# A change to a kernel

A Trainium2 kernel in raw Bass. Each change is traced through the code before it is run; then its result is given, and at the end why.

## The inputs

From the reference program:

~~~python
D_MODEL = 1024
BATCH = 1
SEQ = 256
DEPTH = 2
N_EVEN = (DEPTH + 1) // 2
N_ODD = DEPTH // 2
N_Q_HEADS = 8
N_KV_HEADS = 2
HEAD_DIM = 64
Q_GROUP = N_Q_HEADS // N_KV_HEADS
WINDOW = 128
ATTN_BLOCK = 128
ALIBI_MAX = 8.0
CONV_WIDTH_B = D_MODEL // 2
CONV_GROUPS_B = 8
CONV_K_B = 3
Q_DIM = N_Q_HEADS * HEAD_DIM
KV_DIM = N_KV_HEADS * HEAD_DIM
EVEN_IN = Q_DIM + 2 * KV_DIM + 3 * CONV_WIDTH_B
EVEN_MIX = Q_DIM + CONV_WIDTH_B
EVEN_SPLITS = (Q_DIM, Q_DIM + KV_DIM, Q_DIM + 2 * KV_DIM, Q_DIM + 2 * KV_DIM + CONV_WIDTH_B, Q_DIM + 2 * KV_DIM + 2 * CONV_WIDTH_B)
LRU_WIDTH = D_MODEL
LRU_HEADS = 8
LRU_HEAD_DIM = LRU_WIDTH // LRU_HEADS
CONV_K_C = 4
LRU_C = 8.0
D_FF = (D_MODEL * 7) // 2
N_EXPERTS = 8
TOP_K = 2
MOE_BLOCK = 128
NORM_EPS = 1e-6
NEG_INF = -1e30
MIX_WIDTH = D_MODEL
FOX_HEADS = MIX_WIDTH // (4 * HEAD_DIM)
MOBA_HEADS = MIX_WIDTH // (4 * HEAD_DIM)
RWKV_HEADS = MIX_WIDTH // (2 * HEAD_DIM)
FOX_WIDTH = FOX_HEADS * HEAD_DIM
RWKV_DECAY_LORA = 64
def setup_inputs(seed=0):
    out = dict(first_inputs(seed))
    for name, value in second_inputs(seed + 1).items():
        if name != "x":
            out[name + "_2"] = value
    return out
def setup_inputs(seed=0):
    import zlib
    import numpy as np
    out = dict(_drawn_inputs(seed))
    spreads = {}
    factors = {'hy_q_gain': 6.197,
     'hy_k_gain': 3.004,
     'rg_gate_a_b': 6.388,
     'rg_gate_x_b': 8.0,
     'ffn1_norm_2': 4.118,
     'mix_norm_2': 2.913,
     'fox_q_gain_2': 8.0,
     'fox_k_gain_2': 8.0,
     'moba_q_gain_2': 8.0,
     'moba_k_gain_2': 8.0,
     'rwkv_k_k_2': 7.026,
     'rwkv_ln_w_2': 6.002,
     'rwkv_ln_b_2': 5.882,
     'xattn_norm_2': 8.0,
     'xattn_mem_norm_2': 8.0,
     'xattn_q_gain_2': 8.0,
     'xattn_k_gain_2': 8.0,
     'ffn2_norm_2': 5.72}
    for name, (base, spread) in spreads.items():
        noise = np.random.default_rng([zlib.crc32(name.encode()), seed]).standard_normal(out[name].shape)
        drawn = base * np.exp(spread * noise) if base else spread * noise
        out[name] = __import__('jax').numpy.asarray(drawn.astype(out[name].dtype))
    for name, factor in factors.items():
        out[name] = (out[name] * factor).astype(out[name].dtype)
    return out
~~~

## The kernel

This version passes the check below. Parts that the changes do not touch are left out, as marked.

~~~python
from contextlib import ExitStack, contextmanager
import concourse.bass as bass
from concourse import mybir
F32 = mybir.dt.float32
FR = mybir.dt.float32r
I32 = mybir.dt.int32
U32 = mybir.dt.uint32
ALU = mybir.AluOpType
ACT = mybir.ActivationFunctionType
AX = mybir.AxisListType
P = 128
D = 1024
DC = D // P
S = 256
TT = S // P
HALF = 512
# ... lines 17 to 27 left out
HD = 64
RW = 64
NRW = S // RW
LEVELS = (1, 2, 4, 8, 16, 32)
# ... lines 32 to 34 left out
        self.eng, self.sem = eng, sem
# ... lines 36 to 42 left out
        for i, per in self.loops:
# ... lines 44 to 46 left out
    def next(self, name, count=1):
        self.n[name] = self.n.get(name, 0) + count
        return self.now(name)
# ... lines 50 to 65 left out
        self.at, self.used = 0, set()
    def next(self):
        s = self.at % NSLOT
        self.at += 1
        return s
# ... lines 71 to 77 left out
    out, at = [], 0
# ... lines 79 to 112 left out
SEMAPHORES = (
# ... lines 114 to 116 left out
    "bonus_psum", "tokens_psum", "gram_psum", "akv_psum", "inv_x_psum", "inv_y_psum",
# ... lines 118 to 127 left out
    "gram_ready", "inv_ready", "solved_dve", "state_ready", "y_var", "y_normed", "rwkv_ready", "out_ready",
# ... lines 129 to 136 left out
def build(nc, A, out):
    ctx = ExitStack()
    def sb(name, shape, dt=F32):
        return ctx.enter_context(nc.sbuf_tensor(name, shape, dt))
    with ctx:
        sem = {name: ctx.enter_context(nc.semaphore(name)) for name in SEMAPHORES + PASS_SEMAPHORES}
        sem_over = sem | {name: ctx.enter_context(nc.semaphore(name + "_over")) for name in PASS_SEMAPHORES}
        banks = ctx.enter_context(nc.psum_tensor("banks", [P, 8, HALF], F32))
        gu = [banks[:, i, :] for i in range(2)]
        tr = [banks[:, 2 + i, :] for i in range(2)]
        acc = [banks[:, 4 + i, :] for i in range(4)]
        sbank = [banks[:, 0:2, :], banks[:, 6:8, :]]
# ... lines 149 to 167 left out
        ident = sb("ident", [P, P])
# ... lines 169 to 174 left out
        rmask = sb("rmask", [P, 4, RW])
        lvl = sb("lvl", [P, 2, len(LEVELS), RW], mybir.dt.uint8)
# ... lines 177 to 183 left out
        epsc = sb("epsc", [P, 4])
# ... lines 185 to 200 left out
        took = sb("took", [P, 24])
# ... lines 202 to 210 left out
        def region(at, *shape, dt=None):
            n = 1
            for k in shape:
                n *= k
            v = arena[:, at:at + n]
            if dt is not None:
                v = v.bitcast(dt)
            if len(shape) == 2:
                return v.rearrange("p (a b) -> p a b", a=shape[0])
            if len(shape) == 3:
                return v.rearrange("p (a b c) -> p a b c", a=shape[0], b=shape[1])
            if len(shape) == 4:
                return v.rearrange("p (a b c d) -> p a b c d", a=shape[0], b=shape[1], c=shape[2])
            return v
        part_i, col_i = region(18432, P, dt=I32), region(18560, P, dt=I32)
        lv_a, lv_b, lv_c = (region(18688 + P * i, RW, dt=I32) for i in range(3))
        own_i = region(20352, RW, dt=I32)
        awin_i = region(19072, S, dt=I32)
        pos_i = region(19328, S, dt=I32)
        ang = region(19584, 3, S)
        z0 = region(0, 19, S)
        gcu = region(19 * S, 4, S + 2)
        cv = region(19 * S + 4 * (S + 2), 4, S)
        g_y, g_x, g_xc = region(0, DC, S), region(2048, DC, S + 3), region(4128, DC, S)
        g_r, g_i, g_t = region(6176, DC, S), region(8224, DC, S), region(10272, DC, S)
        g_m = region(12320, DC, S)
        mflat = mixT[:, :, :].rearrange("p c s -> p (c s)")
        sel, selg, *selT = (mflat[:, TT * P * i:TT * P * i + TT * P].rearrange("p (t s) -> p t s", t=TT) for i in range(4))
        gain_row = pT[:, :, :, :].rearrange("p a b s -> p (a b s)")
        ye = mflat[:, D:2 * D]
        zr, fsc, sqm = region(6144, 15, S + 1), region(10000, 6, S), region(11536, 2, 2, S)
        lora_w, lw, ra = region(12560, 3, HALF), region(14336, 4, S), region(15360, 4, S)
        q2 = xn[:, :, :].rearrange("p t d -> p (t d)").rearrange("p (c s) -> p c s", s=S)
        v2 = [sg, moba_v]
        zd, kk = mixT[:, 2:6, :], region(10000, 4, S)
        inv_q, inv_k = (a.rearrange("p a b c -> p (a b c)") for a in (hot[:, :, :, :], route[:, 1:2, :, :]))
        sdec = route[:, 0, :, :].rearrange("p a b -> p (a b)").rearrange("p (c n) -> p c n", n=NRW)
        cw, ew, ei = lw, region(5120, 4, S), region(12560, 4, S)
# ... lines 249 to 254 stand in the diff
        Xb = region(17408, 4, S)
        MQ, St = region(18432, 3, 4, 2, HD), region(21504, 3, 4, HD)
        yS = region(20480, TT, HALF)
        Tm = xn[:, 0, :].rearrange("p (u s) -> p u s", s=RW)
        Um = hT[:, 0:4, :].rearrange("p c (u s) -> p (c u) s", s=RW)
        xk, xv, xq = (mem[:, 0, :].rearrange("p (h s) -> p h s", h=4), mem[:, 1, :].rearrange("p (t n) -> p t n", t=TT),
                      region(4096, 4, S))
        sqb = [sc[:, i, :, :].rearrange("p a b -> p (a b)") for i in range(2)]
        rtb = [pT[:, i, :, :].rearrange("p a b -> p (a b)") for i in range(2)]
        def col(name, i=0):
            return pv1[:, V1[name][0] + i:V1[name][0] + i + 1]
# ... lines 266 to 271 left out
        def split_views(load, *flat):
# ... lines 273 to 276 left out
            return ([flat[0][:, 0:DC * width].rearrange("p (q o m) -> p q o m", o=1, m=m).to_broadcast(
# ... lines 278 to 314 left out
        def _(sp):
            w = Turns(sp, sem)
            slots = Slots()
            def load(parts, w=w, slots=slots, what="full"):
# ... lines 319 to 322 left out
                for dst, src in parts(s):
                    sp.dma_start(dst, src).then_inc(w.sem[f"slot{s}_{what}"], 16)
# ... lines 325 to 340 left out
            def load_experts(w, slots):
                Wg, Wu, Wd = (A[n][0] for n in ("moe_w_gate", "moe_w_up", "moe_w_down"))
                def tiles(parts, early):
                    for i in range(2):
# ... lines 345 to 349 left out
                        for dst, src in parts(i)(s):
                            sp.dma_start(dst, src).then_inc(w.sem[f"slot{s}_raw"], 16)
# ... lines 352 to 416 left out
        def _(pe):
# ... lines 418 to 424 left out
            def turn(dst, src):
                return nc.tensor.transpose(dst, src, ident[0:src.shape[0], 0:src.shape[0]])
# ... lines 427 to 432 left out
            def transpose_h(split=False, src=xn):
                for t in range(TT):
                    pe.wait_ge(sem["xn_ready"], w.next("xn_ready"))
                    for cp in range(DC // 2):
                        for i in range(2):
                            c = 2 * cp + i
                            ins = turn(hbank[cp][:, i * S + t * P:i * S + t * P + P], src[:, t, c * P:c * P + P])
# ... lines 440 to 447 left out
            def begin_fill():
# ... lines 449 to 452 left out
                return gu[n % 2]
# ... lines 454 to 495 left out
            def ffn(n):
# ... lines 497 to 514 left out
                def gate_up(k, f):
# ... lines 516 to 519 left out
                    project(u, 1, f, gu[f][:, S:2 * S]).then_inc(sem["gate_up_psum"], 1)
# ... lines 521 to 551 left out
            def expert_ffn(w):
                pairs = {"gate": (DC, HALF), "up": (DC, HALF), "down": (4, D)}
                def halves(kind, *at):
                    n = pair_of(kind, *at)
                    c, width = pairs[kind]
                    return [a.rearrange("p s (c n) -> p (s c) n", c=c // 2) for a in (
                        w_up[:, 2 * (n % 3):2 * (n % 3) + 2, :], w_low[:, 2 * (n % 2):2 * (n % 2) + 2, :])]
# ... lines 559 to 796 left out
            def squares_summed(squares, bank, at):
                for a in range(squares.shape[1]):
                    for t in range(TT):
                        o = at + 4 * a + 2 * t
                        ins = mm(bank[:, o:o + 2], squares[:, a, t * P:t * P + P], blk64[:, 0:P:HD], start=True, stop=True)
                ins.then_inc(sem["sumsq_psum"], 1)
            def spread(inverse, bank):
                for a in range(2):
                    for t in range(TT):
                        for h in range(2):
                            o = 4 * a + 2 * t + h
                            ins = mm(bank[64 * h:64 * h + 64, a * S + t * P:a * S + t * P + P],
                                     inverse[:, o:o + 1].to_broadcast([P, HD]), ident[:, :], start=True, stop=True)
                ins.then_inc(sem["spread_psum"], 1)
            def mix_projections():
# ... lines 812 to 863 left out
                def lora(j):
# ... lines 865 to 869 left out
                    for p in range(4):
                        o, cs = (tr[1], acc[1])[p // 2][:, (p % 2) * S:(p % 2) * S + S], slice(p * P, p * P + P)
                        if j < 2:
                            r = slice(64 * j, 64 * j + 64)
                            ins = mm(o, lora_w[r, 0, cs], zr[r, 12, 1:S + 1], start=True, stop=True)
                        else:
                            mm(o, lora_w[:, 1, cs], zr[:, 13, 1:S + 1], start=True, stop=False)
                            ins = mm(o, lora_w[0:32, 2, cs], zr[0:32, 14, 1:S + 1], start=False, stop=True)
# ... lines 878 to 919 left out
                transpose_h(split=True, src=mem)
# ... lines 921 to 933 left out
            def rwkv():
                for n in range(4):
# ... lines 936 to 939 left out
                    for t in range(TT):
                        if n:
                            pe.wait_ge(sem["tokens_copied"], w.next("tokens_copied"))
                        for p in range(4):
                            ts = slice(t * P, t * P + P)
                            src = (zr[:, 8 + p, 1 + t * P:1 + t * P + P], Kh[:, p, ts], Bh[:, p, ts], AR[:, p, t, 0, :])[n]
                            ins = turn(tr[t][:, p * P:p * P + P], src)
                        ins.then_inc(sem["tokens_psum"], 1)
                pe.wait_ge(sem["bonus_ready"], w.next("bonus_ready"))
                for k in range(4):
                    t, pp = k // 2, k % 2
                    if k >= 2:
                        pe.wait_ge(sem["gram_ready"], w.next("gram_ready", 2))
                    bank = (gu, acc)[k % 2]
                    for p in (2 * pp, 2 * pp + 1):
                        for cc in range(2):
                            rs, ts = slice(RW * cc, RW * cc + RW), slice(t * P + RW * cc, t * P + RW * cc + RW)
                            for i, keys in enumerate((Bh, Kh)):
                                o = (p - 2 * pp) * S + i * P
# ... lines 959 to 965 stand in the diff
                def crossed(banks_, slots_):
                    for i in range(2):
                        for j in range(slots_):
                            for k, b in enumerate(banks_):
                                yield b, k, j, (i + k) % 2
                pe.wait_ge(sem["gram_ready"], w.next("gram_ready", 2))
                for q, pair in enumerate((gu, acc[2:4])):
# ... lines 973 to 986 stand in the diff
                for k in range(n):
                    for q, pair in enumerate((gu, tr)):
                        pe.wait_ge(sem["inv_ready"], w.next("inv_ready"))
                        if k == 0 and q == 1:
# ... lines 991 to 1012 stand in the diff
                    r, u = halves(c), 8 * (c // 2) + h
                    return r, u, SW[r, u, 0, :], SW[r, u, 1, :]
                def moves(c, b, h):
                    r, u, _, wk = solved(c, h)
                    d, o = halves(h), (h // 2) * P
                    if c < NRW - 1:
                        mm(b[d, o:o + HD], wk, Bt[r, c // 2, h * HD:h * HD + HD], start=True, stop=True)
                    return mm(b[d, o + HD:o + P], wk, G[r, u, 1, :], start=True, stop=True)
                def gains(c, b, h):
                    r, u, sa, _ = solved(c, h)
                    o, cs = slice((h // 2) * HD, (h // 2) * HD + HD), slice(h * HD, h * HD + HD)
                    mm(b[halves(h), o], Bt[r, c // 2, cs], sa, start=True, stop=False)
                    return mm(b[halves(h), o], Kt[r, c // 2, cs], Vt[r, c // 2, cs], start=False, stop=True)
                def own_reads(c, h):
                    r, u, sa, _ = solved(c, h)
                    o = acc[c // 2][r, h * HD:h * HD + HD]
                    mm(o, G[r, u, 1, :], sa, start=True, stop=False)
                    return mm(o, G[r, u, 3, :], Vt[r, c // 2, h * HD:h * HD + HD], start=False, stop=True)
                pe.wait_ge(sem["solved_act"], w.next("solved_act"))
                pe.wait_ge(sem["solved_dve"], w.next("solved_dve"))
                for h in range(8):
                    gains(0, acc[2], h)
                    ins = moves(1, gu[0], h)
# ... lines 1036 to 1042 left out
                for h in range(8):
                    gains(2, tr[1], h)
                    ins = moves(3, gu[1], h)
# ... lines 1046 to 1049 left out
                for c in range(1, NRW - 1):
                    pe.wait_ge(sem["state_ready"], w.next("state_ready"))
                    pe.wait_ge(sem["moves_copied"], w.next("moves_copied"))
                    for p in range(4):
                        for d in range(2):
                            ins = mm((gu[0], acc[2])[d][halves(d), p * HD:p * HD + HD], MQ[halves(d), c - 1, p, 0, :],
                                     St[halves(d), c - 1, p, :], start=True, stop=True)
# ... lines 1057 to 1062 left out
                for c in range(1, NRW):
# ... lines 1064 to 1067 left out
                    for p in range(4):
                        for d in range(2):
                            ins = mm((tr[0], gu[1])[d][halves(c), (c // 2) * S + p * HD:(c // 2) * S + p * HD + HD],
                                     MQ[halves(d), c - 1, p, 1, :], St[halves(d), c - 1, p, :], start=True, stop=True)
# ... lines 1072 to 1085 left out
        def _(act):
# ... lines 1087 to 1096 left out
            for name, src, n in flat1:
                act.dma_start(rows[V1[name][0]:V1[name][1], 0, :],
                              src.rearrange("(r k) -> r k", k=P)).then_inc(sem["rows_loaded"], 16)
            for name, src in (("qg", A["hy_q_gain"][0]), ("kg", A["hy_k_gain"][0])):
                for h in range(2):
                    act.dma_start(rows[V1[name][0]:V1[name][1], 0, h * HD:h * HD + HD],
                                  src.rearrange("(r k) -> r k", r=1)).then_inc(sem["rows_loaded"], 16)
            def square_sum(src, wait=True):
                for t in range(TT):
                    if wait:
                        act.wait_ge(sem["x_ready"], w.next("x_ready"))
                    f(xn[:, t, :], src[:, t, :], ACT.Square,
                      accum_out=ss[:, 0, t:t + 1]).then_inc(sem["act_done"], w.mark("act_done"))
                    act.wait_ge(sem["act_done"], w.now("act_done"))
                    f(ss[:, 1, t:t + 1], ss[:, 0, t:t + 1], ACT.Sqrt, scale=1.0 / D,
                      bias=epsc[:, 0:1]).then_inc(sem["rms_ready"], 1)
# ... lines 1113 to 1120 left out
            def copy_fill(n, parts, freed=None):
                act.wait_ge(sem["proj_psum"], w.next("proj_psum"))
                for j, (dst, src, fn, kw) in enumerate(parts):
                    ins = f(dst, src, fn, **kw)
# ... lines 1125 to 1128 left out
            def two(n, d0, d1, freed, fn=ACT.Copy, rows_=P):
                b = gu[n % 2]
                copy_fill(n, [(d0, b[0:rows_, 0:S], fn, {}), (d1, b[0:rows_, S:2 * S], fn, {})], freed)
            def halves(n, dst, rows_, freed):
                b = gu[n % 2]
                copy_fill(n, [(dst[0:rows_, i * P:i * P + P], b[0:rows_, i * P:i * P + P], ACT.Copy, {})
                              for i in range(2)], freed)
# ... lines 1136 to 1144 left out
            def norm_ffn(n, gain):
# ... lines 1146 to 1151 left out
                def silu(j):
                    act.wait_ge(sem["gate_up_psum"], w.next("gate_up_psum"))
                    f(sg[:, j, :], gu[j][:, 0:S], ACT.Silu).then_inc(sem["silu_ready"], 1)
# ... lines 1155 to 1172 left out
            def head_square(i, pair):
                f(sqb[i % 2].rearrange("p (a b) -> p a b", a=2), pair, ACT.Square).then_inc(sem["squares_ready"], 1)
            def head_root(i, inv):
# ... lines 1176 to 1178 left out
                f(rtb[i % 2], tr[i % 2][:, :], ACT.Sqrt, scale=inv, bias=epsc[:, 0:1]).then_inc(sem["root_ready"], 1)
# ... lines 1180 to 1193 left out
            def attention(units):
                n = len(units)
                for i in range(n + 2):
                    if i < n:
                        u, b = units[i], i % 2
                        act.wait_ge(sem["maxima_ready"], w.next("maxima_ready"))
                        src = sc[:, b, :, :] if ("slope" in u or "causal" in u) else sbank[b][:, :, 0:S]
# ... lines 1201 to 1203 left out
                        for h in range(2):
                            ins = f(sc[:, b, h, 0:nk], src[:, h, 0:nk], ACT.Exp, bias=negmx[:, b, h:h + 1],
# ... lines 1206 to 1213 left out
                    if i >= 2:
                        u, b = units[i - 2], acc[i % 2]
                        act.wait_ge(sem["attn_psum"], w.next("attn_psum"))
                        src = b[:, 0:2 * P].rearrange("p (h s) -> p h s", h=2) if u["wide"] else b[:, 0:P]
                        f(u["dst"], src, ACT.Copy).then_inc(sem["attn_copied"], 1)
# ... lines 1219 to 1225 left out
            act.dma_start(sinks[:, 0:8], A["hy_sinks"][0:1, :].to_broadcast([P, 8])).then_inc(sem["inputs_loaded"], 16)
            act.dma_start(pos_i[:, :], A["positions_2"][0:1, :].to_broadcast([P, S])).then_inc(sem["inputs_loaded"], 16)
# ... lines 1228 to 1231 left out
            for k in range(len(MIX0_LOADS)):
                s = slots.next()
                if k == 3:
                    halves(k, z0[:, 6, :], P, s)
# ... lines 1236 to 1288 left out
            for i in range(2):
                cs = slice(4 * i, 4 * i + 4)
                f(g_r[:, cs, :], g_r[:, cs, :], ACT.Exp).then_inc(sem["decay_ready"], 1)
            for i in range(2):
                cs = slice(4 * i, 4 * i + 4)
                act.wait_ge(sem["mult_sq_ready"], w.next("mult_sq_ready"))
                f(g_m[:, cs, :], g_m[:, cs, :], ACT.Sqrt, scale=-1.0).then_inc(sem["mult_ready"], 1)
            slots.at += 4
            act.dma_start(gain_row[:, :], A["norm_ffn"][1:2, :].to_broadcast([P, D])).then_inc(sem["inputs_loaded"], 16)
# ... lines 1298 to 1301 left out
            def expert_ffn(w):
# ... lines 1303 to 1310 left out
                def silu():
                    act.wait_ge(w.sem["gate_up_psum"], w.next("gate_up_psum"))
                    f(sg[:, :, :], gu[0].rearrange("p (a s) -> p a s", a=2), ACT.Silu).then_inc(w.sem["silu_ready"], 1)
# ... lines 1314 to 1381 left out
            def mix_projections():
                units = units_causal(0) + units_causal(1)
                upper = proj_upper(mix2_at, MIX2_LOADS + XKV_LOADS)
                def sums_root(i):
                    act.wait_ge(sem["sumsq_psum"], w.next("sumsq_psum"))
                    f(inv_q[:, 8 * i:8 * i + 8], tr[1][:, 8 * i:8 * i + 8], ACT.Sqrt, scale=1.0 / HD,
                      bias=epsc[:, 0:1]).then_inc(sem["root_ready"], 1)
# ... lines 1389 to 1402 left out
                def turned(i):
# ... lines 1404 to 1491 left out
                f(sqm[:, :, :, :].rearrange("p a b s -> p (a b) s"), kk[:, :, :], ACT.Square).then_inc(sem["squares_ready"], 1)
# ... lines 1493 to 1538 left out
            def rwkv():
# ... lines 1540 to 1543 left out
                for t in range(TT):
                    act.wait_ge(sem["tokens_psum"], w.next("tokens_psum"))
                    f(AA[:, 8 * t:8 * t + 8, 1, :], tr[t][:, :].rearrange("p (h d) -> p h d", h=8), ACT.Copy).then_inc(sem["tokens_copied"], 1)
# ... lines 1547 to 1550 left out
                for k in range(len(LEVELS) - 1):
                    for q in range(2):
                        act.wait_ge(sem["inv_x_psum"], w.next("inv_x_psum"))
                        f(Xb[:, 2 * q:2 * q + 2, :], banks[:, 2 * q:2 * q + 2, 0:S], ACT.Copy).then_inc(sem["inv_x_ready"], 1)
                for t in range(TT):
                    act.wait_ge(sem["solved_psum"], w.next("solved_psum"))
                    f(SW[:, 8 * t:8 * t + 4, :, :].rearrange("p u a d -> p (u a d)"), (gu, tr)[t][0], ACT.Copy).then_inc(sem["solved_act"], 1)
# ... lines 1558 to 1565 left out
                for t in range(TT):
                    act.wait_ge(sem["y_var"], w.next("y_var"))
                    f(gnst[:, 2, :], gnst[:, 1, :], ACT.Sqrt, scale=1.0 / HD, bias=epsc[:, 1:2]).then_inc(sem["y_root"], 1)
# ... lines 1569 to 1578 left out
        def _(dve):
# ... lines 1580 to 1600 left out
            def norm(src, dst=xn):
                for t in range(TT):
# ... lines 1603 to 1605 left out
                    v.tensor_scalar(dst[:, t, :], src[:, t, :], ss[:, 1, t:t + 1], None, ALU.mult).then_inc(sem["xn_ready"], 1)
# ... lines 1607 to 1630 left out
            def attention_parts(units, bank_of):
                def maxima(i):
                    u, b = units[i], i % 2
                    nk = u["nk"]
                    bank = bank_of(i)
                    src = bank[:, :, 0:nk]
                    dst = sc[:, b, :, 0:nk]
                    dve.wait_ge(sem["scores_psum"], w.next("scores_psum"))
                    if "slope" in u:
# ... lines 1640 to 1644 left out
                        src = dst
                    elif "causal" in u:
                        v.tensor_tensor(dst, src, cmask[:, None, S - nk:S].to_broadcast([P, 2, nk]), ALU.add).then_inc(sem["dve_done"], w.mark("dve_done"))
                        dve.wait_ge(sem["dve_done"], w.now("dve_done"))
                        src = dst
# ... lines 1650 to 1658 left out
                def normalise(i):
# ... lines 1660 to 1667 left out
                    v.tensor_tensor(sc[:, b, :, 0:nk], sc[:, b, :, 0:nk],
                                          rsum[:, b, :, None].to_broadcast([P, 2, nk]), ALU.mult).then_inc(sem["probs_ready"], 1)
# ... lines 1670 to 1705 left out
            def norm_ffn(n, gain, scale, first=False):
# ... lines 1707 to 1714 left out
                def hidden_rows(j):
                    dve.wait_ge(sem["silu_ready"], w.next("silu_ready"))
                    v.tensor_tensor(sg[:, j, :], sg[:, j, :], gu[j][:, S:2 * S], ALU.mult).then_inc(sem["dve_done"], w.mark("dve_done"))
# ... lines 1718 to 1777 left out
            def setup_masks(k):
                for m, (a, b) in enumerate(((part_i[:, 0:RW], own_i), (own_i, part_i[:, 0:RW]))):
# ... lines 1780 to 1787 left out
                    v.tensor_tensor(lvl[:, m, k, :], lv_a[:, :], lv_c[:, :], ALU.mult).then_inc(sem["dve_done"], w.mark("dve_done"))
# ... lines 1789 to 1857 left out
            for cs in halves_:
                dve.wait_ge(sem["decay_ready"], w.next("decay_ready"))
                v.tensor_tensor(g_m[:, cs, :], g_r[:, cs, :], g_r[:, cs, :], ALU.mult).then_inc(sem["dve_done"], w.mark("dve_done"))
# ... lines 1861 to 1864 left out
            for cs in halves_:
                dve.wait_ge(sem["mult_ready"], w.next("mult_ready"))
                v.memset(g_m[:, cs, 0:1], 1.0).then_inc(sem["dve_done"], w.mark("dve_done"))
                dve.wait_ge(sem["dve_done"], w.now("dve_done"))
                v.tensor_tensor(g_m[:, cs, :], g_m[:, cs, :], g_i[:, cs, :], ALU.mult).then_inc(sem["dve_done"], w.mark("dve_done"))
# ... lines 1870 to 1873 left out
                v.tensor_tensor(mixT[:, cs, :], g_t[:, cs, :], g_y[:, cs, :], ALU.mult).then_inc(sem["lru_ready"], 1)
# ... lines 1875 to 1916 left out
            def expert_ffn(w):
# ... lines 1918 to 1935 left out
                def chosen(mine):
                    for i in range(2):
                        dve.wait_ge(sem["chosen_h_up"], w.next("chosen_h_up"))
                        own = slice(mine * P, mine * P + P)
                        v.tensor_tensor(hT_low[:, 4 * i:4 * i + 4, own], acc[2 + i].rearrange("p (c s) -> p c s", c=4),
                                        hT_up[:, 4 * i:4 * i + 4, own].bitcast(F32), ALU.subtract).then_inc(sem["chosen_h_ready"], 1)
# ... lines 1942 to 1967 left out
                def finish():
                    for h in range(2):
                        dve.wait_ge(sem["expert_psum"], w.next("expert_psum"))
                        for t in range(TT):
                            o = x[:, t, h * HALF:h * HALF + HALF]
                            ins = v.tensor_tensor(o, o, (acc[2 + h], gu[h])[t][:, :], ALU.add)
# ... lines 1974 to 2009 left out
            for t in range(TT):
                v.memset(took[:, t:t + 1], 0.0).then_inc(sem["x_ready"], 1)
# ... lines 2012 to 2037 left out
            def mix_projections():
# ... lines 2039 to 2046 left out
                def scaled(i):
                    dve.wait_ge(sem["spread_psum"], w.next("spread_psum"))
                    pair = q2[:, 2 * i:2 * i + 2, :]
                    v.scalar_tensor_tensor(pair, pair, col2(("fqg", "fkg", "mqg", "mkg")[i]),
# ... lines 2051 to 2107 left out
                for i in range(2):
                    dve.wait_ge(sem["rope_psum"], w.next("rope_psum"))
                    q, turned = q2[:, 4 + 2 * i:6 + 2 * i, :], sqm[:, i, :, :]
                    v.tensor_tensor(turned, (tr[1], acc[1])[i].rearrange("p (a b) -> p a b", a=2),
                                    sinT[:, None, :].to_broadcast([P, 2, S]), ALU.mult)
                    v.tensor_tensor(q, q, cosT[:, None, :].to_broadcast([P, 2, S]), ALU.mult).then_inc(sem["dve_done"], w.mark("dve_done"))
                    dve.wait_ge(sem["dve_done"], w.now("dve_done"))
                    v.tensor_tensor(q, q, turned, ALU.add).then_inc(sem["rope_ready"], 1)
# ... lines 2116 to 2129 left out
                for p in range(4):
                    ins = v.tensor_scalar(kk[:, p, :], k_[:, p, :], col2("k_k", p), None, ALU.mult)
# ... lines 2132 to 2161 left out
                for i in range(2):
                    dve.wait_ge(sem["spread_psum"], w.next("spread_psum"))
                    o = kk[:, 2 * i:2 * i + 2, :]
# ... lines 2165 to 2167 left out
                v.tensor_tensor(ra[:, :, :], ra[:, :, :], kk[:, :, :], ALU.mult).then_inc(sem["dve_done"], w.mark("dve_done"))
                lower(17)
                dve.wait_ge(sem["decays_ready"], w.next("decays_ready", 2))
                v.tensor_tensor(Kh, k_, ei[:, :, :], ALU.mult).then_inc(sem["tokens_in"], w.mark("tokens_in"))
                dve.wait_ge(sem["dve_done"], w.now("dve_done"))
                v.scalar_tensor_tensor(Bh[:, :, :], ra[:, :, :], -1.0, ei[:, :, :], ALU.mult, ALU.mult).then_inc(sem["tokens_in"], w.mark("tokens_in"))
                lower(18)
                for i in range(2):
                    dve.wait_ge(sem["bonus_psum"], w.next("bonus_psum"))
                    ins = v.tensor_tensor(bon[:, 2 * i:2 * i + 2, :], acc[2 + i].rearrange("p (a b) -> p a b", a=2),
                                          v_[:, 2 * i:2 * i + 2, :], ALU.mult)
                ins.then_inc(sem["bonus_ready"], 1)
                ends = ew[:, :, :].rearrange("p a (c s) -> p a c s", s=RW)
                v.tensor_copy(sdec, ends[:, :, :, RW - 1])
                dve.wait_ge(sem["proj_copied"], w.next("proj_copied", 4))
# ... lines 2183 to 2192 stand in the diff
                                    ident[:, None, RW:P].to_broadcast([P, 2 * 8, RW]), ALU.add)
            def rwkv():
                for k in range(4):
                    t, pp = k // 2, k % 2
                    dve.wait_ge(sem["gram_psum"], w.next("gram_psum"))
                    for h in range(2):
                        u = 8 * t + 4 * pp + h
                        v.tensor_tensor(G[:, u:u + 3:2, :, :], (gu, acc)[k % 2][h].rearrange("p (a k s) -> p a k s", a=2, k=4),
                                        rmask[:, None, :, :].to_broadcast([P, 2, 4, RW]), ALU.mult).then_inc(sem["gram_ready"], 1)
                def put(M, q, m, k, src):
                    return v.copy_predicated(
                        M[:, 8 * q:8 * q + 8, :].rearrange("p (b j) s -> p b j s", b=2),
                        lvl[:, m, k:k + 1, None, :].to_broadcast([P, 2, 4, RW]), src)
                def quads(at, o):
                    return banks[:, at:at + 2, o:o + S].rearrange("p b (j s) -> p b j s", j=4)
                for q in range(2):
# ... lines 2209 to 2215 stand in the diff
                        v.tensor_copy(took[:, 2 * k + q:2 * k + q + 1], epsc[:, 0:1])
                        if k < len(LEVELS) - 1:
                            put(Tm, q, 0, k, quads(4 + 2 * q, S))
                        put(Um, q, 1, k, quads(4 + 2 * q, 0)).then_inc(sem["inv_ready"], 1)
                for t in range(TT):
                    dve.wait_ge(sem["solved_psum"], w.next("solved_psum"))
                    v.tensor_copy(SW[:, 8 * t + 4:8 * t + 8, :, :].rearrange("p u a d -> p (u a d)"),
                                  (gu, tr)[t][1]).then_inc(sem["solved_dve"], 1)
                def kept(c):
                    gain = (acc[2], acc[3], tr[1])[c][:, 0:S].rearrange("p (a d) -> p a d", a=4)
                    v.tensor_tensor(St[:, c, :, :], St[:, c - 1, :, :], gain, ALU.add).then_inc(sem["dve_done"], w.mark("dve_done"))
                    dve.wait_ge(sem["dve_done"], w.now("dve_done"))
                def moved(c):
                    dve.wait_ge(sem["chain_psum"], w.next("chain_psum"))
                    for d in range(2):
                        r = slice(64 * d, 64 * d + 64)
                        ins = v.tensor_tensor(St[r, c, :, :], St[r, c, :, :], (gu[0], acc[2])[d][r, 0:S].rearrange(
                            "p (a d) -> p a d", a=4), ALU.add)
                    ins.then_inc(sem["dve_done"], w.mark("dve_done"))
                    dve.wait_ge(sem["dve_done"], w.now("dve_done"))
                    v.tensor_tensor(St[:, c, :, :], St[:, c, :, :],
                                    sdec[:, :, c:c + 1].to_broadcast([P, 4, HD]), ALU.mult).then_inc(sem["state_ready"], w.mark("state_ready"))
                def reads(c):
                    dve.wait_ge(sem["moves_copied"], w.next("moves_copied"))
                    v.tensor_tensor(MQ[:, c - 1, :, 1, :], MQ[:, c - 1, :, 1, :],
                                    AR[:, :, c // 2, 1, RW * (c % 2):RW * (c % 2) + RW], ALU.add)
                dve.wait_ge(sem["moves_psum"], w.next("moves_psum"))
                v.tensor_tensor(St[:, 0, :, :], acc[2][:, 0:S].rearrange("p (a d) -> p a d", a=4),
                                sdec[:, :, 0:1].to_broadcast([P, 4, HD]), ALU.mult).then_inc(sem["state_ready"], w.mark("state_ready"))
# ... lines 2245 to 2257 left out
                for t in range(TT):
                    y = yS[:, t, :].rearrange("p (h d) -> p h d", h=8)
                    def head(i):
                        return gnst[:, i, :, None].to_broadcast([P, 8, HD])
                    r = slice(0 if t else RW, P)
                    for d, b in enumerate((tr[0], gu[1])):
# ... lines 2264 to 2269 left out
                    v.tensor_scalar(gnst[:, 0, :], gnst[:, 0, :], 1.0 / HD, None, ALU.mult).then_inc(sem["dve_done"], w.mark("dve_done"))
# ... lines 2271 to 2280 left out
                for t in range(TT):
                    dve.wait_ge(sem["yT_ready"], w.next("yT_ready"))
                    o, ts = mixT[:, 2:6, t * P:t * P + P], slice(t * P, t * P + P)
                    v.tensor_tensor(o, o, bon[:, :, ts], ALU.add).then_inc(sem["dve_done"], w.mark("dve_done"))
                    dve.wait_ge(sem["dve_done"], w.now("dve_done"))
                    ins = v.tensor_tensor(o, o, rg[:, :, ts], ALU.mult)
# ... lines 2287 to 2291 left out
            for name, dim in (("fqg", HD), ("mqg", HD), ("xqg", P)):
# ... lines 2293 to 2299 left out
        def _(pool):
# ... lines 2301 to 2305 left out
            g.memset(epsc[:, 0:1], EPS).then_inc(sem["pool_done"], w.mark("pool_done"))
            pool.wait_ge(sem["pool_done"], w.now("pool_done"))
            g.memset(ident[:, :], 0.0).then_inc(sem["pool_done"], w.mark("pool_done"))
# ... lines 2309 to 2317 left out
            select(ident[:, :], [[-1, P]], ALU.not_equal, 1.0, 0, 1).then_inc(sem["pool_done"], w.mark("pool_done"))
            pool.wait_ge(sem["pool_done"], w.now("pool_done"))
            g.memset(epsc[:, 1:2], GN_EPS).then_inc(sem["first_consts_ready"], 1)
# ... lines 2321 to 2336 left out
            g.memset(keep[:, :].rearrange("p (c s) -> p c s", s=RW)[:, :, 0:1], 0.0).then_inc(sem["pool_done"], w.mark("pool_done"))
# ... lines 2338 to 2345 left out
            for k in range(4):
                for rows_, base in ((P, RW), (RW, 0)):
                    select(rmask[0:rows_, k, :], [[1, RW]], ALU.is_ge if k % 2 else ALU.is_gt, 0.0, base, -1).then_inc(sem["pool_done"], w.mark("pool_done"))
# ... lines 2349 to 2358 left out
            for h in range(2):
                g.iota(own_i[RW * h:RW * h + RW, :], [[1, RW]], base=RW * h, channel_multiplier=0).then_inc(sem["pool_done"], w.mark("pool_done"))
# ... lines 2361 to 2370 left out
            def load_rows_table(i, name, at, src, n, last=P):
                full = n if last == P else n - 1
                if full:
                    pool.dma_start(rows[at:at + full, i, :], src[0:full * P].rearrange(
                        "(r k) -> r k", k=P)).then_inc(sem["rows2_loaded"], 16)
                if last != P:
                    pool.dma_start(rows[at + full:at + n, i, 0:last],
                                  src[full * P:full * P + last].rearrange("(r k) -> r k", r=1)
                                  ).then_inc(sem["rows2_loaded"], 16)
            pool.wait_ge(sem["rows_zeroed"], w.next("rows_zeroed"))
            for l in range(DEPTH2):
# ... lines 2382 to 2389 left out
                pool.dma_start(rows[V2["fb"][0]:V2["fb"][1], 1 + l, :].rearrange("o (r k) -> o r k", k=4),
                              A["fox_f_bias_2"][l:l + 1, None, :].to_broadcast([1, P // 4, 4])
                              ).then_inc(sem["rows2_loaded"], 16)
                load_rows_table(1 + l, "r_k", V2["r_k"][0], A["rwkv_r_k_2"][l].rearrange("h k -> (h k)"), 4)
                for name, key in (("fqg", "fox_q_gain_2"), ("fkg", "fox_k_gain_2"),
                                  ("mqg", "moba_q_gain_2"), ("mkg", "moba_k_gain_2")):
                    for h in range(2):
                        pool.dma_start(rows[V2[name][0]:V2[name][1], 1 + l, h * HD:h * HD + HD],
                                      A[key][l].rearrange("(r k) -> r k", r=1)).then_inc(sem["rows2_loaded"], 16)
            for l in range(DEPTH2):
                pool.wait_ge(sem["x_ready"], lora_from[l])
                for dst, src in ((lora_w[0:64, 0, :], A["rwkv_w2_2"][l]), (lora_w[64:P, 0, :], A["rwkv_a2_2"][l]),
                                 (lora_w[:, 1, :], A["rwkv_g2_2"][l, 0:P, :]), (lora_w[0:32, 2, :], A["rwkv_g2_2"][l, P:P + 32, :])):
                    pool.dma_start(dst, src).then_inc(sem["lora_loaded"], 16)
# ... lines 2404 to 2417 left out
~~~

## The check

Each version is built for the chip and then run in the instruction-level simulator with its race detector on. The run must end, and the outputs must be finite and agree with the reference within bounds. A version can fail by a data race, a semaphore race, a deadlock, NaN or inf, wrong values, a read of memory that it has not written, or a refusal by the build. The simulator fills memory that was never written with NaN and refuses most reads of bytes that still belong to an earlier tile.

## Change 1, to the kernel above

~~~diff
--- before.py
+++ after.py
@@ -249,6 +249,7 @@
         Bh, Kh = ra, sc[:, :, :, :].rearrange("p a b s -> p (a b) s")
         Bt, Kt, Vt = region(0, TT, HALF), region(1024, TT, HALF), pT[:, :, :, :].rearrange("p t b s -> p t (b s)")
         AR, bon = region(2048, 4, TT, 2, P), region(4096, 4, S)
+        AR4 = region(2048, 4, TT, 4, RW)
         rg = xn[:, 1, :].rearrange("p (c s) -> p c s", s=S)
         G = region(9216, 2 * 8, 4, RW)
         AA, SW = region(13312, 2 * 8, 2, HD), region(15360, 2 * 8, 2, HD)
@@ -959,7 +960,7 @@
                                 for h in range(2):
                                     r = slice(64 * h, 64 * h + 64)
                                     ins = mm(bank[h][rs, o:o + P], keys[r, p, ts],
-                                             AR[r, p, t, :, RW * cc:RW * cc + RW], start=True, stop=True)
+                                             AR4[r, p, t, (slice(1, 3), slice(0, 4, 3))[cc], :], start=True, stop=True)
                     ins.then_inc(sem["gram_psum"], 1)
                 def halves(c):
                     return slice(RW * (c % 2), RW * (c % 2) + RW)
@@ -973,14 +974,16 @@
                     if q == 1:
                         pe.wait_ge(sem["gram_ready"], w.next("gram_ready", 2))
                     for b, k, j, c in crossed(pair, 4):
-                        r = halves(c)
-                        ins = mm(b[r, j * RW:j * RW + RW], G[r, 8 * q + 4 * k + j, 0, :], ident[r, r],
+                        r, ro = halves(c), halves(c + 1)
+                        mm(b[r, j * RW:j * RW + RW], G[r, 8 * q + 4 * k + j, 0, :], ident[r, r],
+                           start=True, stop=True)
+                        ins = mm(b[ro, S + j * RW:S + j * RW + RW], ident[r, r], G[r, 8 * q + 4 * k + j, 0, :],
                                  start=True, stop=True)
                     ins.then_inc(sem["inv_y_psum"], 1)
                 pe.wait_ge(sem["tokens_copied"], w.next("tokens_copied", 2))
                 for b, t, h, c in crossed(tr, 8):
                     r = halves(c)
-                    ins = mm(b[r, h * HD:h * HD + HD], G[r, 8 * t + h, 2, :], Vt[r, t, h * HD:h * HD + HD],
+                    ins = mm(b[halves(c + 1), h * HD:h * HD + HD], G[r, 8 * t + h, 2, :], Vt[r, t, h * HD:h * HD + HD],
                              start=True, stop=True)
                 ins.then_inc(sem["akv_psum"], 1)
                 n = len(LEVELS) - 1
@@ -991,22 +994,22 @@
                             pe.wait_ge(sem["akv_ready"], w.next("akv_ready"))
                         for b, i, j, c in crossed(pair, 4):
                             r, u = halves(c), 8 * q + 4 * i + j
-                            ins = mm(b[r, j * RW:j * RW + RW], G[r, u, 0, :], Tm[r, u, :], start=True, stop=True)
+                            ins = mm(b[halves(c + 1), j * RW:j * RW + RW], G[r, u, 0, :], Tm[r, u, :], start=True, stop=True)
                         ins.then_inc(sem["inv_x_psum"], 1)
                     for q in range(2):
                         pe.wait_ge(sem["inv_x_ready"], w.next("inv_x_ready"))
                         for b, i, j, c in crossed(acc[2 * q:2 * q + 2], 4):
-                            r, u = halves(c), 8 * q + 4 * i + j
-                            x_ = Xb[r, 2 * q + i, j * RW:j * RW + RW]
-                            ins = mm(b[r, j * RW:j * RW + RW], x_, Um[r, u, :], start=True, stop=True)
+                            r, ro, u = halves(c), halves(c + 1), 8 * q + 4 * i + j
+                            x_ = Xb[ro, 2 * q + i, j * RW:j * RW + RW]
+                            ins = mm(b[ro, j * RW:j * RW + RW], x_, Um[ro, u, :], start=True, stop=True)
                             if k < n - 1:
-                                ins = mm(b[r, S + j * RW:S + j * RW + RW], Um[r, u, :], x_, start=True, stop=True)
+                                ins = mm(b[r, S + j * RW:S + j * RW + RW], Um[ro, u, :], x_, start=True, stop=True)
                         ins.then_inc(sem["inv_y_psum"], 1)
                 for t in range(TT):
                     pe.wait_ge(sem["inv_ready"], w.next("inv_ready"))
                     for b, i, j, c in crossed((gu, tr)[t], 4):
-                        r, u = halves(c), 8 * t + 4 * i + j
-                        ins = mm(b[r, j * P:j * P + P], Um[r, u, :], AA[r, u, :, :].rearrange("p a d -> p (a d)"),
+                        r, ro, u = halves(c), halves(c + 1), 8 * t + 4 * i + j
+                        ins = mm(b[r, j * P:j * P + P], Um[ro, u, :], AA[ro, u, :, :].rearrange("p a d -> p (a d)"),
                                  start=True, stop=True)
                     ins.then_inc(sem["solved_psum"], 1)
                 def solved(c, h):
@@ -2183,10 +2186,11 @@
                 for t in range(TT):
                     ts = slice(t * P, t * P + P)
                     v.tensor_tensor(AR[:, :, t, 1, :], r_[:, :, ts], ew[:, :, ts], ALU.mult)
-                    before = AR[:, :, t, 0, :].rearrange("p a (c s) -> p a c s", s=RW)
-                    keys = kk[:, :, ts].rearrange("p a (c s) -> p a c s", s=RW)
-                    v.tensor_tensor(before[:, :, :, 1:RW], keys[:, :, :, 1:RW], ends[:, :, 2 * t:2 * t + 2, 0:RW - 1], ALU.mult)
-                    ins = v.tensor_copy(before[:, :, :, 0], keys[:, :, :, 0])
+                keys = kk[:, :, :].rearrange("p a (c s) -> p a c s", s=RW)
+                for cc in range(2):
+                    before = AR4[:, :, :, 1 - cc, :]
+                    v.tensor_tensor(before[:, :, :, 1:RW], keys[:, :, cc:NRW:2, 1:RW], ends[:, :, cc:NRW:2, 0:RW - 1], ALU.mult)
+                    ins = v.tensor_copy(before[:, :, :, 0], keys[:, :, cc:NRW:2, 0])
                 ins.then_inc(sem["gram_in"], 1)
                 for M in (Tm, Um):
                     v.tensor_tensor(M, ident[:, None, 0:RW].to_broadcast([P, 2 * 8, RW]),
@@ -2209,7 +2213,7 @@
                     dve.wait_ge(sem["inv_y_psum"], w.next("inv_y_psum"))
                     v.tensor_copy(took[:, q:q + 1], epsc[:, 0:1])
                     put(Tm, q, 0, 0, quads(0 if q == 0 else 6, 0))
-                    put(Um, q, 1, 0, G[:, 8 * q:8 * q + 8, 0, :].rearrange("p (b j) s -> p b j s", b=2)).then_inc(sem["inv_ready"], 1)
+                    put(Um, q, 1, 0, quads(0 if q == 0 else 6, S)).then_inc(sem["inv_ready"], 1)
                 for k in range(1, len(LEVELS)):
                     for q in range(2):
                         dve.wait_ge(sem["inv_y_psum"], w.next("inv_y_psum"))
~~~

### Trace

1. The diff in order.
- Views: `AR4 = region(2048, 4, TT, 4, RW)` aliases `AR`, seen as four 64-column blocks.
- PE gram: the moving operand becomes two blocks of `AR4`, chosen by `cc`.
- PE first inverse step: one matmul still transposes `G[...,0,:]`. A new one copies `G` to the other partition half, at columns S..2S of banks 0,1 (q=0) or 6,7 (q=1).
- PE akv: the output moves to `halves(c + 1)` of `tr`.
- PE X, Y and solve: the outputs of X and of Y's first product and the halves of `Xb`, `Um` and `AA` are exchanged.
- DVE: "before" columns are written to block `1 - cc` of `AR4`.
- DVE: the first `put(Um, ...)` reads PSUM columns S.. instead of `G`. No semaphore count changes.

2. Does the block numbering fit? `AR` row (p,t) is 256 floats: k=0 at 0..127, k=1 at 128..255. As `AR4`, k=1 is blocks 2 (cc=0) and 3 (cc=1). DVE writes before(cc=0) to block 1 and before(cc=1) to block 0. PE reads `slice(1, 3)` = blocks 1,2 for cc=0 and `slice(0, 4, 3)` = blocks 0,3 for cc=1. Each gives [64,2,64], before then r, matching `o:o + P`. The partition comes from dim 0 alone, and the free steps are 192 or 64 and 1. This closes.

3. Do the DVE shapes fit? `before[:, :, :, 1:RW]` is [128,4,2,63]. `keys[:, :, cc:NRW:2, 1:RW]` takes chunks 0,2 or 1,3, giving [128,4,2,63], as does `ends[:, :, cc:NRW:2, 0:RW - 1]`. Chunk 2t+cc lands at tile t. Column 0 is written by the `tensor_copy`. Across both trips blocks 0 and 1 of every (p,t) are full, while blocks 2,3 come from the preceding t loop. `ins` is the last of these DVE instructions and carries `gram_in`. The VectorE queue is strict FIFO, so that count covers the earlier writes. The matching wait falls in left-out lines, but its count is untouched.

4. Who else reads `AR`? `reads(c)` takes `AR[:, :, c // 2, 1, ...]`, the r half, unchanged. The n=3 transpose takes `AR[:, p, t, 0, :]`. Its token rows 0..63 are now chunk cc=1 and rows 64..127 are cc=0. ACT copies all rows to `AA[..., 1, :]`, so chunk c of that operand sits in half `c + 1`. The solve reads `AA[ro, u, :, :]`, which agrees.

5. The other half of `AA`: akv computes `G[r, 8 * t + h, 2, :]` transposed times `Vt[r, ...]` and writes `b[halves(c + 1), ...]`. Chunk c goes to half ro. Both c occur for every (bank, h) through `crossed(tr, 8)`: bank 0 has c=0 then 1, bank 1 has c=1 then 0. All 128 rows are written. The copy into `AA[..., 0, :]` is left out; its semaphore protocol is untouched, and no printed line gives it a partial row range.

6. First inverse step, q=0, i=0, j=0, bank 0, c=0: r=0:64, ro=64:128. The first mm writes rows 0..63, columns 0..63, with G transposed. The second has stationary `ident[r, r]` and moving `G[r, 0, 0, :]`, so its result is G itself at rows 64..127, columns 256..319. Both contract 64 partitions starting at r. For i=1, c=1 the halves swap. After both i every row of columns 0..511 is written. `put(Um, q, 1, 0, quads(..., S))` reads columns 256..511, all covered, after `inv_y_psum`.

7. Is the widened PSUM area free? Gram k=2 filled all of `gu`, and DVE reads it into `G`. Waits by `gram_ready`: k=2 waits 2, k=3 waits 4, the first inverse step waits 6, and q=1 waits 8. Six means k=0,1,2 are read, so banks 0,1 are free. Banks 6,7 held the bonus product, and `pe.wait_ge(sem["bonus_ready"], ...)` comes earlier. Then `inv_ready` is attached to the `Um` put, the last DVE read of those banks. PE waits on it before X writes `gu` in k=0, and the q=1 `inv_ready` precedes Y into banks 6,7. DVE reading banks 0,1 for q=0 coincides with PE in 6,7 or `tr` (2,3), which are other banks. No collision between engines.

8. Recurrence, k=0: X is `G[r].T @ Tm[r]` written to ro, and `Xb` is copied over all partitions, so chunk c is at ro. Y: `x_.T @ Um[ro]` goes to `b[ro, 0..]` and feeds `Um` at ro. `Um[ro].T @ x_` goes to `b[r, S..]` and feeds `Tm` at r. Each table keeps its placement. A middle trip k=2 is the same. At k=4 PE skips S.. because `k < n - 1` fails, and DVE at k=5 skips `Tm`. The solve contracts `Um[ro]` with `AA[ro]` and writes `b[r]`, so `SW` is natural again and `solved(c, h)` is right.

9. Initial values and masks: `Um` starts as ident columns 0:64 plus 64:128, identical in both halves. `rmask` masks key rows, which stay in place. `lvl` compares `part_i` with `own_i`, whose base is `RW * h` in half h. Both sides shift by 64 together and levels stop at 32. The exact mask arithmetic is left out, but block levels within 64 are unaffected by that common shift. There is no visible wrong value here.

10. Are accumulation bits hurt? `first_mm` clears bits for a bank × quadrant, not data. Every changed matmul is `start=True, stop=True`, so no partial sum is open when another clears. Closed.

11. Do two row tiles write one bank × quadrant together? The Trainium skill's PSUM page says such simultaneous writes collide. Formerly each chunk kept to its own quadrants. In the first step, bank 0 at i=0 gets row tile 0 in both halves, and at i=1 row tile 64 in both halves. The turn, j=3 to j=0, runs: A bank 0 row tile 0 out 0..63; B bank 0 row tile 0 out 64..127; C bank 1 row tile 64 out 64..127; D bank 1 row tile 64 out 0..63; E bank 0 row tile 64 out 64..127. B and E share bank 0 and quadrants 2,3.

12. Can B and E overlap? Between them stand C and D. C uses E's own subarrays (row 64, column 64), so E streams after C. The TensorE page measures matmuls as monotone in start and end, and C has B's length (64 columns), so B ends no later than C. Y has the same spacing at its turn: two bank-1 matmuls, the first in E's subarrays. At k=4 only one lies between, and then each bank quadrant receives one row tile. akv, X and solve also keep one row tile per quadrant. The bytes are disjoint. The access is spaced, though a detector that treats different row tiles as unordered could object.

13. Weighing: placement is consistent from `AR4` through `SW`, waits cover the new PSUM columns, and operands are in bounds. The riskiest new access is the row-tile change inside one bank quadrant at the turn of i. It is closed by the `crossed` order, which puts the other bank's matmuls, in the same subarrays, between the two. The forecast is a pass, with a PSUM conflict as the main remaining doubt.

Verdict before the run: it passes the check (chance of passing: 72 in 100).

### Result

The version failed with a data race.

~~~text
PsumBankConflict: PSUM bank conflict (core 0): PE WRITE(banks) and the earlier PE WRITE(banks) both use PSUM bank 0, partitions 64-95, and nothing orders them: the earlier instruction is PE instruction #9728 and engine PE is only synchronized with PE instructions through #9698. PSUM collision: two Tensor Engine matmuls from different row tiles (stationary operands at SBUF partitions 0 and 64, tiling mode 64x64) write the same PSUM bank quadrant (partitions 64-127 and 64-127) without ordering. The PE array runs different row tiles of one tiling mode concurrently; on trn2 this is NRT error 1004 (PSUM_COLLISION) at 4 or more fp32 columns per matmul and silently wrong sums at 1-2 columns.
Prior Instruction I-12930 :  PE Matmult out=[dt.float32@banks_set+262592:[[4096, 64], [1, 64]]] in=[dt.float32@arena_set+9984:[[22528, 64], [1, 64]], dt.float32@ident_set:[[128, 64], [1, 64]]] start_tensor_calc=True stop_tensor_calc=True tile_size=(64, 64) tile_position=(0, 64) 
Current Instruction I-12933 :  PE Matmult out=[dt.float32@banks_set+262144:[[4096, 64], [1, 64]]] in=[dt.float32@ident_set+8256:[[128, 64], [1, 64]], dt.float32@arena_set+1451008:[[22528, 64], [1, 64]]] start_tensor_calc=True stop_tensor_calc=True tile_size=(64, 64) tile_position=(64, 64) 
~~~

## Trying a fix

Step 11 found it: I-12930 is B, row tile 0, and I-12933 is E, row tile 64; both write bank 0, partitions 64-127, and PE is synchronized only through #9698. Y repeats this while `k < n - 1`. One product kind per bank gives each quadrant one row tile.

~~~diff
--- before.py
+++ after.py
@@ -976,7 +976,8 @@
                     for b, k, j, c in crossed(pair, 4):
                         r, ro = halves(c), halves(c + 1)
-                        mm(b[r, j * RW:j * RW + RW], G[r, 8 * q + 4 * k + j, 0, :], ident[r, r],
+                        o = slice((4 * k + j) * RW, (4 * k + j) * RW + RW)
+                        mm(pair[0][r, o], G[r, 8 * q + 4 * k + j, 0, :], ident[r, r],
                            start=True, stop=True)
-                        ins = mm(b[ro, S + j * RW:S + j * RW + RW], ident[r, r], G[r, 8 * q + 4 * k + j, 0, :],
+                        ins = mm(pair[1][ro, o], ident[r, r], G[r, 8 * q + 4 * k + j, 0, :],
                                  start=True, stop=True)
                     ins.then_inc(sem["inv_y_psum"], 1)
@@ -1002,7 +1003,8 @@
                             r, ro, u = halves(c), halves(c + 1), 8 * q + 4 * i + j
                             x_ = Xb[ro, 2 * q + i, j * RW:j * RW + RW]
-                            ins = mm(b[ro, j * RW:j * RW + RW], x_, Um[ro, u, :], start=True, stop=True)
+                            o = slice((4 * i + j) * RW, (4 * i + j) * RW + RW)
+                            ins = mm(acc[2 * q][ro, o], x_, Um[ro, u, :], start=True, stop=True)
                             if k < n - 1:
-                                ins = mm(b[r, S + j * RW:S + j * RW + RW], Um[ro, u, :], x_, start=True, stop=True)
+                                ins = mm(acc[2 * q + 1][r, o], Um[ro, u, :], x_, start=True, stop=True)
                         ins.then_inc(sem["inv_y_psum"], 1)
                 for t in range(TT):
@@ -2208,11 +2210,11 @@
                         M[:, 8 * q:8 * q + 8, :].rearrange("p (b j) s -> p b j s", b=2),
                         lvl[:, m, k:k + 1, None, :].to_broadcast([P, 2, 4, RW]), src)
-                def quads(at, o):
-                    return banks[:, at:at + 2, o:o + S].rearrange("p b (j s) -> p b j s", j=4)
+                def quads(at):
+                    return banks[:, at, :].rearrange("p (b j s) -> p b j s", b=2, j=4)
                 for q in range(2):
                     dve.wait_ge(sem["inv_y_psum"], w.next("inv_y_psum"))
                     v.tensor_copy(took[:, q:q + 1], epsc[:, 0:1])
-                    put(Tm, q, 0, 0, quads(0 if q == 0 else 6, 0))
-                    put(Um, q, 1, 0, quads(0 if q == 0 else 6, S)).then_inc(sem["inv_ready"], 1)
+                    put(Tm, q, 0, 0, quads(0 if q == 0 else 6))
+                    put(Um, q, 1, 0, quads(1 if q == 0 else 7)).then_inc(sem["inv_ready"], 1)
                 for k in range(1, len(LEVELS)):
                     for q in range(2):
@@ -2220,6 +2222,6 @@
                         v.tensor_copy(took[:, 2 * k + q:2 * k + q + 1], epsc[:, 0:1])
                         if k < len(LEVELS) - 1:
-                            put(Tm, q, 0, k, quads(4 + 2 * q, S))
-                        put(Um, q, 1, k, quads(4 + 2 * q, 0)).then_inc(sem["inv_ready"], 1)
+                            put(Tm, q, 0, k, quads(5 + 2 * q))
+                        put(Um, q, 1, k, quads(4 + 2 * q)).then_inc(sem["inv_ready"], 1)
                 for t in range(TT):
                     dve.wait_ge(sem["solved_psum"], w.next("solved_psum"))
~~~

In the first step and in Y, each bank now takes row tile 0 in one half and row tile 64 in the other. Eight 64-column blocks fill 512 columns exactly, and `quads` reads them in the same head order. Bank pairs and counts are unchanged, so the existing waits still order reuse. The remaining risk is a later fault hidden by this one, such as a left-out akv copy or an order that the exchanged halves disturb. Chance of passing: 85 in 100.

The patched version passed the check.

The pass confirms that one product kind per bank removes the reported conflict, and it bears out the exchanged halves from `AR4` to `SW`; the patched version was not run on a chip. This is a cure: the change keeps all its matmuls and no wait is added. The Y hunks were never tested alone, so that Y would have failed rests on the code. No printed line shows a further place to mend.

## Why change 1 failed

The rule stands in the Trainium skill's PSUM page and in the message: different row tiles of one tiling mode must not write one bank quadrant unordered. Before the change, the first inverse step and Y wrote the same partition half that they read, so each quadrant of a bank took one row tile between two waits.

The skill measured error 1004 for such writes. Whether this pair, with two matmuls between them and the first of those two on the later one's subarrays, overlaps on a chip is not settled.

The trace in hindsight. Step 11 found the exact pair. Step 12 went wrong: "C uses E's own subarrays (row 64, column 64), so E streams after C", and "so B ends no later than C". It took a timing argument from measured monotone ends as an ordering between row tiles. The PSUM page leaves that synchronization to software, and no wait stands inside the `crossed(pair, 4)` loop between i=0 and i=1. Step 13 then called the access "closed by the `crossed` order", though step 12 itself had allowed that a detector might object. That order alternates banks but supplies no semaphore.

Step 12 was right that Y shares the pattern at the turn, and that k=4 leaves one row tile per quadrant. The placement in steps 2 to 9 agrees with the patched version, which keeps the same halves and the `crossed` order and changes only the banks and the columns within them.

To carry over. When a change moves the partitions or banks that matmuls read or write, tabulate row tile against bank and quadrant for every matmul between two waits. If one quadrant of a bank gets two row tiles of one tiling mode with no wait or explicit drain between them that covers the earlier write, count it as a conflict, however the matmuls are spaced.
